# A change to a kernel

A Trainium2 kernel in raw Bass. Each change is traced through the code before it is run; then its result is given, and at the end why.

## The inputs

From the reference program:

~~~python
D_MODEL = 1024
BATCH = 1
SEQ = 1024
DEPTH = 1
DEC_BATCH = 1
DEC_SEQ = 32
PAST_LEN = 1024
CHUNK = 64
EPS = 1e-6
D_CONV = D_MODEL
CONV_W = 3
N_HEADS = 8
HEAD_DIM = 64
V_DIM = 2 * HEAD_DIM
QK_WIDTH = N_HEADS * 2 * HEAD_DIM
ATTN_WIDTH = N_HEADS * V_DIM
ROPE_THETA = 10000.0
Q_BLOCK = 128
IN_SPLITS = [D_CONV, 2 * D_CONV, 3 * D_CONV,
             3 * D_CONV + QK_WIDTH,
             3 * D_CONV + 2 * QK_WIDTH,
             3 * D_CONV + 2 * QK_WIDTH + ATTN_WIDTH]
IN_WIDTH = 3 * D_CONV + 2 * QK_WIDTH + ATTN_WIDTH + 2 * D_MODEL
N_KEYS = 128
N_EXPERTS = N_KEYS * N_KEYS
PEER_HEADS = 8
PEER_TOPK = 16
D_KEY = 256
PEER_BLOCK = 128
kernel_name = 'hybrid_conv_diffattn_peer_stream_step'
_drawn_inputs = setup_inputs
def setup_inputs(seed: int = 0) -> dict:
    key = jax.random.key(seed)
    ks = jax.random.split(key, 24)
    L = DEPTH
    nrm = lambda k, shape, scale: jax.random.normal(k, shape, jnp.float32) * scale
    return {
        'x_prompt': nrm(ks[0], (BATCH, SEQ, D_MODEL), 1.0),
        'x_sample': nrm(ks[1], (DEC_BATCH, DEC_SEQ, D_MODEL), 1.0),
        'cache_k': nrm(ks[2], (L, DEC_BATCH, PAST_LEN, N_HEADS, 2, HEAD_DIM), 1.0),
        'cache_v': nrm(ks[3], (L, DEC_BATCH, PAST_LEN, N_HEADS, V_DIM), 1.0),
        'state_conv': nrm(ks[4], (L, DEC_BATCH, CONV_W - 1, D_CONV), 1.0),
        'norm1_g': 1.0 + nrm(ks[5], (L, D_MODEL), 0.02),
        'w_in': nrm(ks[6], (L, D_MODEL, IN_WIDTH), D_MODEL ** -0.5),
        'b_gate': nrm(ks[7], (L, 2, D_MODEL), 0.02),
        'conv_w': nrm(ks[8], (L, CONV_W, D_CONV), CONV_W ** -0.5),
        'q_norm_g': 1.0 + nrm(ks[9], (L, HEAD_DIM), 0.02),
        'k_norm_g': 1.0 + nrm(ks[10], (L, HEAD_DIM), 0.02),
        'lam_q1': nrm(ks[11], (L, HEAD_DIM), 0.1),
        'lam_k1': nrm(ks[12], (L, HEAD_DIM), 0.1),
        'lam_q2': nrm(ks[13], (L, HEAD_DIM), 0.1),
        'lam_k2': nrm(ks[14], (L, HEAD_DIM), 0.1),
        'subln_g': 1.0 + nrm(ks[15], (L, V_DIM), 0.02),
        'w_conv_out': nrm(ks[16], (L, D_CONV, D_MODEL), D_CONV ** -0.5),
        'w_attn_out': nrm(ks[17], (L, ATTN_WIDTH, D_MODEL), ATTN_WIDTH ** -0.5),
        'w_o': nrm(ks[18], (L, D_MODEL, D_MODEL), D_MODEL ** -0.5),
        'norm2_g': 1.0 + nrm(ks[19], (L, D_MODEL), 0.02),
        'peer_wq': nrm(ks[20], (L, D_MODEL, PEER_HEADS * D_KEY), D_MODEL ** -0.5),
        'peer_q_g': 1.0 + nrm(ks[21], (L, D_KEY), 0.02),
        'peer_subkeys': nrm(ks[22], (L, 2, N_KEYS, D_KEY // 2), (D_KEY // 2) ** -0.5),
        'peer_u': nrm(jax.random.fold_in(ks[23], 0), (L, N_EXPERTS, D_MODEL), D_MODEL ** -0.5),
        'peer_v': nrm(jax.random.fold_in(ks[23], 1), (L, N_EXPERTS, D_MODEL), PEER_HEADS ** -0.5),
    }
def setup_inputs(seed=0):
    import zlib
    import numpy as np
    out = dict(_drawn_inputs(seed))
    spreads = {}
    factors = {'b_gate': 4.938, 'q_norm_g': 3.45, 'subln_g': 9.822, 'norm2_g': 4.022, 'peer_q_g': 11.8}
    for name, (base, spread) in spreads.items():
        noise = np.random.default_rng([zlib.crc32(name.encode()), seed]).standard_normal(out[name].shape)
        drawn = base * np.exp(spread * noise) if base else spread * noise
        out[name] = __import__('jax').numpy.asarray(drawn.astype(out[name].dtype))
    for name, factor in factors.items():
        out[name] = (out[name] * factor).astype(out[name].dtype)
    return out
~~~

## The kernel

This version passes the check below. Parts that the changes do not touch are left out, as marked.

~~~python
from contextlib import ExitStack
import numpy as np
# ... lines 3 to 8 stand in the diff
AX = mybir.AxisListType
ds = bass.ds
P = 128
D = 1024
DC = D // P
SEQ, DEC = 1024, 32
ROWS = SEQ + DEC
NT = SEQ // P
PAST = 1024
HEADS = 8
HD = 64
VD = 128
CHUNK = 64
EPS = 1e-6
# ... lines 23 to 27 left out
TOPK = 16
# ... lines 29 to 31 left out
SLOTS = PH * TOPK
RING = 8
WRING = 6
QUAD = 4
DIAGS = 8
# ... lines 37 to 54 left out
def rows_of(t):
    return DEC if isinstance(t, int) and t == NT else P
# ... lines 57 to 64 left out
def build_norm1(nc, A, keep):
    with ExitStack() as ctx:
        def sb(name, shape, dt=F32):
            return ctx.enter_context(nc.sbuf_tensor("n1_" + name, shape, dt))
        s = semaphores(ctx, nc, "n1", "gain consts x_in0 x_in1 x_in2 sq_done re_done r_done xn_done tr_done ident_done lam_d lam_e ahead")
# ... lines 70 to 83 left out
        ps = [ctx.enter_context(nc.psum_tensor(f"n1_ps{b}", [P, 2, 512], F32)) for b in range(FIRST)]
# ... lines 85 to 120 left out
        def _(pool):
            ident = keep["ident"]
# ... lines 123 to 131 left out
                nc.gpsimd.tensor_tensor(rr[:, b:b + 1], rr[:, b:b + 1], keep["mhalf"][:, 0:1],
                                        ALU.pow).then_inc(s["r_done"], 1)
# ... lines 134 to 160 left out
        def _(pe):
            pe.wait_ge(s["ident_done"], 1)
            for b in range(FIRST):
                pe.wait_ge(s["xn_done"], b + 1)
                for c in range(DC):
                    last = nc.tensor.transpose(ps[b][:, c // 4, c % 4 * P:(c % 4 + 1) * P], xn[:, b, c * P:(c + 1) * P],
# ... lines 167 to 201 left out
def half_of(b):
    return slice(b * P // 2, (b + 1) * P // 2)
# ... lines 204 to 212 left out
def build_tail(nc, A, keep):
    with ExitStack() as ctx:
        def sb(name, shape, dt=F32):
            return ctx.enter_context(nc.sbuf_tensor("tl_" + name, shape, dt))
# ... lines 217 to 223 left out
        landed = [ctx.enter_context(nc.semaphore(f"tl_landed{k}")) for k in range(RING)]
# ... lines 225 to 229 left out
        ring = [parts(keep["mix"] if k < 4 else ringx, k % 4 * 2 * D, 2, D) for k in range(RING)]
# ... lines 231 to 247 left out
        X = parts(u1, 5216, 3, D)
# ... lines 249 to 259 left out
        U = sb("U", [P, NMAX + 4])
        Y = sb("Y", [P, NMAX + 2])
        cw = sb("cw", [P, 3, DC])
# ... lines 263 to 271 stand in the diff
        ones = sb("ones", [P, 1])
        bg = sb("bg", [P, 2, DC])
        gq = sb("gq", [P, 2])
# ... lines 275 to 299 stand in the diff
        hg = sb("hg", [P, TOPK])
        hw = sb("hw", [P, TOPK])
        dg = sb("dg", [P, DIAGS, P // 2])
        eye = sb("eye", [P, P // 2])
        ps = ctx.enter_context(nc.psum_tensor("tl_ps", [P, 8, 512], F32))
        acc = ps[:, 0:2, :].rearrange("p a b -> p (a b)")
        quarters = [(b, h) for h in range(2) for b in range(2)]
        ident, ut = keep["ident"], keep["ut"]
# ... lines 308 to 313 left out
        def rows_in(ap, t):
            return ap[t * P:t * P + rows_of(t), :]
# ... lines 316 to 323 left out
        def keys_of_unit(rb, par, rows, i, t):
# ... lines 325 to 359 left out
        def _(sp):
# ... lines 361 to 402 left out
            def attend(rb):
# ... lines 404 to 414 left out
                    sp.wait_ge(s[f"kt_out{par}"], 8 * DC * rb)
                    sp.wait_ge(s[f"v_out{par}"], 8 * DC * rb)
                load_prior_keys(g0)
# ... lines 418 to 424 stand in the diff
                for h in range(DC - 1):
                    g = g0 + h
                    load_prior_keys(g + 1)
# ... lines 428 to 439 left out
            def load_x(rb):
# ... lines 441 to 445 left out
                for i, t in enumerate(BLOCKS[rb][2]):
                    sp.dma_start(X[:rows_of(t), i, :], x_rows(t)).then_inc(s["x_in"], 16)
# ... lines 448 to 450 left out
            for e in range(3):
                sp.dma_start(rest_in[e], x_rows(3 + e)).then_inc(n_in[e], 16)
# ... lines 453 to 455 left out
            sp.dma_start(g2b[:], A["norm2_g"].to_broadcast([P, D])).then_inc(s["gain"], 16)
            attend(0)
            for rb in range(PASSES):
                tiles = BLOCKS[rb][2]
                if rb:
                    attend(rb)
                for m in range(-CONV[rb], MID):
                    if m == 45:
# ... lines 464 to 472 stand in the diff
                    if m == 50 and rb + 1 < PASSES:
                        if rb == 0:
                            sp.wait_ge(s["rope_out"], 16)
# ... lines 476 to 482 left out
                    if m == 8 and rb + 1 == PASSES:
                        sp.wait_ge(s["y_done"], 3 * DC)
                        with nc.allow_non_contiguous_dma(reason="two rows of state, channels in partitions"):
                            for j in range(2):
                                for k, name in enumerate(("conv_prompt", "conv_sample")):
# ... lines 488 to 494 stand in the diff
                sp.wait_ge(s[f"v_out{par}"], stored_keys(3 * DC - 1))
            sp.wait_ge(s["y_out"], 32 * NT + 16)
        @block.gpsimd
        def _(pool):
            nc.gpsimd.memset(ones[:], 1.0)
            nc.gpsimd.memset(ssx[:], 1.0)
            nc.gpsimd.memset(sel[:], 0.0)
            nc.gpsimd.memset(eye[:], 0.0)
            nc.gpsimd.iota(iou[:], pattern=[[1, TOPK]], base=0, channel_multiplier=0)
            pool.drain()
            nc.gpsimd.tensor_copy(iot[:], iou[:])
            pool.drain()
            pool.sem_inc(s["setup"], 1)
            for q in range(4):
                nc.gpsimd.affine_select(out=sel[:], in_=sel[:], compare_op=ALU.not_equal, fill=1.0, base=-DEC * q,
                                        pattern=[[-1, DEC]], channel_multiplier=1)
# ... lines 511 to 516 left out
            def norms():
                for e in range(6):
# ... lines 519 to 521 left out
                    nc.gpsimd.tensor_scalar(rn[:n, e:e + 1], ssn[:n, e:e + 1], EPS, None, ALU.add).then_inc(s["n_re"], 1)
                    pool.wait_ge(s["n_re"], e + 1)
                    nc.gpsimd.tensor_tensor(rn[:n, e:e + 1], rn[:n, e:e + 1], keep["mhalf"][:n, 0:1], ALU.pow).then_inc(s["n_rd"], 1)
                    if e < 3:
                        yield norm_at(e, 2.5)
                        pool.wait_ge(s["n_xn"], e + 1)
                        pool.dma_start(rest_in[e][:rows_of(6 + e), :], x_rows(6 + e)).then_inc(n_in[e + 3], 16)
            def attend(rb):
                for u in range(-3, 3 * DC + 1):
                    (h, i), before = divmod(u, 3), divmod(u - 1, 3)
                    base = i * PERIOD
                    if u > 0:
# ... lines 534 to 536 left out
                        nc.gpsimd.tensor_scalar(ro[:n, w % 2:w % 2 + 1], so[:n, w % 2:w % 2 + 1], EPS, None,
                                                ALU.add).then_inc(s["ro_e"], 1)
                        pool.wait_ge(s["ro_e"], w + 1)
                        nc.gpsimd.tensor_tensor(ro[:n, w % 2:w % 2 + 1], ro[:n, w % 2:w % 2 + 1], keep["mhalf"][:n, 0:1],
                                                ALU.pow).then_inc(s["ro_d"], 1)
                    if h + 1 < DC:
# ... lines 543 to 545 left out
                        nc.gpsimd.tensor_scalar(rr4[:n, j % 2, :], ss4[:n, j % 2, :], EPS, None, ALU.add).then_inc(s["rr_e"], 1)
                        pool.wait_ge(s["rr_e"], j + 1)
                        nc.gpsimd.tensor_tensor(rr4[:n, j % 2, :], rr4[:n, j % 2, :], keep["mhalf"][:n, 0:4],
                                                ALU.pow).then_inc(s["rr_d"], 1)
            def middle(rb):
                conv, ends, turn = plan(rb)
                tiles = BLOCKS[rb][2]
                for i, t in enumerate(tiles):
# ... lines 554 to 560 stand in the diff
                    pair = slice(2 * quad, 2 * quad + 2)
                    nc.gpsimd.tensor_tensor(rq[:, 3 * rb:3 * rb + 3, pair], qse[:, :, pair], keep["mhalf"][:, 0:6].rearrange("p (i h) -> p i h", h=2),
                                            ALU.pow).then_inc(s["rq_done"], 1)
            def gather(q):
# ... lines 565 to 567 left out
                if q >= RING:
                    if npe(q + 1 - RING) > npe(q - RING):
                        pool.wait_ge(s["used_pe"], npe(q + 1 - RING))
                    else:
                        pool.wait_ge(s["used_dve"], ndve(q + 1 - RING))
                nc.gpsimd.indirect_dma_start(
                    out=ring[q % RING].rearrange("p a d -> p (a d)"), out_offset=None, in_=A["peer_uv"],
                    in_offset=bass.IndirectOffsetOnAxis(ap=idx[:, table(t), k:k + 1], axis=0)).then_inc(landed[q % RING], 16)
# ... lines 576 to 585 left out
        def _(pe):
            def norms():
                for e in range(6):
# ... lines 589 to 593 left out
                    for c in range(DC):
                        last = nc.tensor.transpose(ps[:, c // 4, c % 4 * P:c % 4 * P + n], rest_xn[e % 2][:n, c * P:(c + 1) * P],
                                                   ident[:n, :n])
                    last.then_inc(s["n_tr"], 1)
            def landed_block(b):
                pe.wait_ge(l_in[b % WRING], 16 * (b // WRING + 1))
            def attend(rb):
                col, nr, tiles = BLOCKS[rb]
                xn = xn0 if rb == 0 else xnr
                def score(g, i, components):
# ... lines 604 to 613 left out
                    rows = [slice(c * HD, (c + 1) * HD) for c in range(2)]
                    keys = [keys_of_unit(rb, par, rows[c], i, t) for c in range(2)]
                    for j, (k, _) in enumerate(keys[0]):
                        for c in components:
                            src = keys[c][j][1]
                            last = nc.tensor.matmul(scores(t, n, c)[:, k:k + src.shape[1]], qTh[rows[c], par, i * P:i * P + n], src,
# ... lines 620 to 622 left out
                def project(g, i):
# ... lines 624 to 628 left out
                    for c in range(DC):
# ... lines 630 to 639 left out
                        last = nc.tensor.matmul(o, xn[:, c, i * P:i * P + n], w[:, :, c, :], start=(c == 0), stop=(c == DC - 1))
                    last.then_inc(s["pj_done"], 1)
                def turn_weights(g, i, first, last_block):
# ... lines 643 to 650 left out
                    for k in range(first, last_block):
                        m = min(P, nk - k * P)
                        o = ps[:m, 7, k * DEC:(k + 1) * DEC] if t == NT else ps[:, 7, k % 4 * P:(k % 4 + 1) * P]
                        last = nc.tensor.transpose(o, pr[:n, 0, k * P:k * P + m], ident[:n, :n])
                    last.then_inc(s["at_d"], 1)
                def weigh_values(g, i):
# ... lines 657 to 665 left out
                    for k in range(blocks):
# ... lines 667 to 671 left out
                        last = nc.tensor.matmul(ps[:n, 7, 0:VD], aT[:m, k * n:(k + 1) * n], v, start=(k == 0), stop=(k == blocks - 1))
# ... lines 673 to 689 left out
                def conv_block(cc, k):
                    for c in range(DC):
# ... lines 692 to 699 left out
                        last = nc.tensor.matmul(ps[:, (3, 5, 3)[k], 0:nr], w[:, c, :], xn[:, c, 0:nr], start=(c == 0), stop=(c == DC - 1))
# ... lines 701 to 744 left out
            def middle(rb):
# ... lines 746 to 749 left out
                def small(qb):
# ... lines 751 to 755 left out
                    for i in range(3):
                        nc.tensor.matmul(ps[:, 4 + qb % 3, 3 * P + i:3 * P + i + 1], qsq[:, qb % 3, i * P:(i + 1) * P], ones[:],
                                         start=True, stop=True, skip_group_check=True)
                        last = nc.tensor.matmul(ps[:, 4 + qb % 3, i * P:(i + 1) * P], qT[:, qb % 3, i * P:(i + 1) * P],
# ... lines 760 to 764 left out
                for j in range(CONV[rb]):
                    cc, k = divmod(j, 3)
                    for c in range(DC):
# ... lines 768 to 775 left out
                        last = nc.tensor.matmul(ps[:, 2 + 3 * (cc % 2) + k, 0:n], w[:, c, :], xnr[:, c, 0:n], start=(c == 0), stop=(c == DC - 1))
                    last.then_inc(s["z_done"], 1)
                for j in range(32):
                    cc, k = divmod(j, 4)
                    for c in range(DC):
# ... lines 781 to 791 left out
                        last = nc.tensor.matmul(ps[:, 2 + k, 0:n], w[:, c, :], src[k][:, c, 0:n], start=(c == 0), stop=(c == DC - 1))
                    last.then_inc(s["z_done"], 1)
                for c in range(DC):
                    for i, t in enumerate(tiles):
                        m = rows_of(t)
                        for h in range(2):
# ... lines 798 to 802 left out
                            last = nc.tensor.matmul(ps[:m, 2 + 2 * i + h, :], mixT[:, c, i * P:i * P + m],
                                                    low_block(keep, (base + 32 + c) % WRING)[:, h * 512:(h + 1) * 512],
                                                    start=(c == 0), stop=(c == DC - 1))
                    last.then_inc(s["z_done"], 1)
                for i, t in enumerate(tiles):
                    m = rows_of(t)
                    for h in range(2):
                        yield turn + 1 + i + h / 2
                        if h == 0:
                            pe.wait_ge(s["xn_done"], 3 * rb + i + 1)
                        for c in range(4 * h, 4 * h + 4):
                            last = nc.tensor.transpose(ps[:, 2 + 2 * i + h, c % 4 * P:c % 4 * P + m], X[:m, i, c * P:(c + 1) * P],
                                                       ident[:m, :m])
                    last.then_inc(s["xt_done"], 1)
                for qb in range(2 * PH):
                    for c in range(DC):
# ... lines 819 to 826 left out
                        last = nc.tensor.matmul(ps[:, 2 + qb % 2, 0:n], w[:, c, :], xT[:, c, 0:n], start=(c == 0), stop=(c == DC - 1))
                    last.then_inc(s["z_done"], 1)
# ... lines 829 to 833 left out
            def weigh(q):
                t, k = divmod(q, SLOTS)
                pe.wait_ge(s["dg_done"], npe(q) + 1)
                if k == 0 and t:
                    pe.wait_ge(s["part_done"], t)
                elif k == 0:
                    pe.wait_ge(s["n_cp"], 6)
                for b, h in quarters:
                    rows = half_of(b)
                    last = nc.tensor.matmul(ps[half_of(h), b, :], dg[rows, npe(q) % DIAGS, :],
                                            ring[q % RING][rows, 1, h * 512:(h + 1) * 512], start=k == 0,
                                            stop=t == NT and k == DEC - 1, skip_group_check=True)
                last.then_inc(s["used_pe"], 1)
            def add_start(t):
                pe.wait_ge(s["xa_in"], 16 * (t + 1))
                if ndve((t + 1) * SLOTS):
# ... lines 850 to 856 stand in the diff
            first = 0
            for q in range(START, LAST):
                for step in steps:
# ... lines 860 to 864 left out
                        add_start(at // SLOTS)
                first = max(q - LAG + 1, 0)
            pe.wait_ge(s["sel_done"], 1)
# ... lines 868 to 874 stand in the diff
        def _(act):
            def norms():
                for e in range(6):
# ... lines 878 to 880 left out
                    nc.scalar.activation(u1[:n, 0:D], rest_in[e % 3][:n, :], ACT.Square, scale=D ** -0.5,
                                         accum_out=ssn[:n, e:e + 1]).then_inc(s["n_sq"], 1)
                    act.drain()
            def norms_kept():
                for e in range(6):
# ... lines 886 to 888 left out
                    for k in range(2):
                        last = nc.scalar.copy(normed(e)[:, 4 * k:4 * k + 4], ps[:, k, :].rearrange("p (c r) -> p c r", c=4)[:, :, 0:n])
                    last.then_inc(s["n_cp"], 1)
            def attend(rb):
# ... lines 893 to 902 left out
                def keep_weights(g, i, half):
# ... lines 904 to 907 left out
                    if t == NT:
                        nc.scalar.copy(aT[:, 0:DC * DEC], ps[:, 7, 0:DC * DEC])
                        nc.scalar.copy(aT[:DEC, DC * DEC:(DC + 1) * DEC], ps[:DEC, 7, DC * DEC:(DC + 1) * DEC]).then_inc(s["at_c"], 1)
                    else:
                        cols = min(t + 1, 4) * P if half == 0 else (t - 3) * P
                        nc.scalar.copy(aT[:, half * 512:half * 512 + cols], ps[:, 7, 0:cols]).then_inc(s["at_c"], 1)
# ... lines 914 to 918 left out
                def keep_out(g, i):
                    n = rows_of(tiles[i])
                    act.wait_ge(s["to_d"], 3 * g + i + 1)
                    act.wait_ge(s["tq_d"], min(3 * g + i + 4, 3 * DC * (rb + 1)))
                    nc.scalar.copy(oT[:, g % DC, i * P:i * P + n], ps[:, 6, 3 * P:3 * P + n]).then_inc(s["ot_c"], 1)
                def keep_value(g, i):
# ... lines 925 to 931 stand in the diff
                    nc.scalar.copy(Vown[:n, par, i, :], ps[:n, 6, 2 * P:3 * P]).then_inc(s["v_cp"], 1)
                    if j:
                        act.wait_ge(s["ss_d"], j)
                    nc.scalar.activation(sq[:n], ps[:n, 6, 0:2 * P], ACT.Square, scale=HD ** -0.5).then_inc(s["sq_d"], 1)
                def keep_heads(g, i):
# ... lines 937 to 940 left out
                    nc.scalar.copy(qTh[:, par, i * P:i * P + n], ps[:, 6, 0:n])
                    nc.scalar.copy(kTown[:, par, i * P:i * P + n], ps[:, 6, P:P + n]).then_inc(s["tq_c"], 1)
                def store_heads(g):
# ... lines 944 to 948 left out
                    for name, src, done in (("k", kf, f"k_out{par}"), ("v", Vown, f"v_out{par}")):
                        act.dma_start(A[name + "_prompt"][col:col + full * P, cols].rearrange("(t p) n -> p t n", p=P),
                                      src[:, par, 0:full, :]).then_inc(s[done], 16)
                        if rb == 2:
                            act.dma_start(A[name + "_sample"][:, cols], src[:DEC, par, 2, :]).then_inc(s[done], 16)
# ... lines 954 to 956 left out
                for u in range(-3, 3 * DC + 1):
# ... lines 958 to 984 left out
                    if here:
                        if i == 0 and rb == 0:
# ... lines 987 to 990 left out
                            nc.scalar.copy(Cb[:, 0:nr], ps[:, 3, 0:nr]).then_inc(s["c_done"], 1)
# ... lines 992 to 994 left out
            def middle(rb):
# ... lines 996 to 1014 left out
                for i, t in enumerate(tiles):
                    m = rows_of(t)
                    yield ends[39] + 3 + i
                    if rb and i == 0:
                        act.wait_ge(s["r_done"], 3 * rb)
                    act.wait_ge(s["x_done"], 3 * rb + i + 1)
                    nc.scalar.activation(ps[:m, 2 + 2 * i:4 + 2 * i, :].rearrange("p a b -> p (a b)"), X[:m, i, :], ACT.Square,
                                         scale=D ** -0.5, accum_out=ssx[:m, i:i + 1]).then_inc(s["sq_done"], 1)
# ... lines 1023 to 1031 left out
                for qb in range(2 * PH):
# ... lines 1033 to 1040 left out
                    if full < n:
                        nc.scalar.activation(qsq[:, qb % 3, full:].rearrange("p (a b) -> p a b", b=DEC), spread(z[:, full:n]),
                                             ACT.Square, scale=256 ** -0.5)
                        nc.scalar.copy(qT[:, qb % 3, full:].rearrange("p (a b) -> p a b", b=DEC), spread(z[:, full:n]))
                    act.drain().then_inc(s["qt_done"], 1)
                    act.sem_inc(s["a_used"], 1)
            def exps():
                for u, (t, h0, nh) in enumerate(UNITS):
# ... lines 1049 to 1051 left out
            def slot(q):
                t, k = divmod(q, SLOTS)
                j = k % TOPK
# ... lines 1055 to 1059 left out
                gate = nc.scalar.activation(hw[:, j:j + 1], hg[:, j:j + 1], ACT.Copy, scale=gw[:, table(t), k:k + 1])
                if by_dve(q):
                    gate.then_inc(s["hw_done"], 1)
                else:
                    act.drain()
                    if npe(q) >= DIAGS:
                        act.wait_ge(s["used_pe"], npe(q) - DIAGS + 1)
# ... lines 1067 to 1080 stand in the diff
                t, k = divmod(q, SLOTS)
                for step in steps:
# ... lines 1083 to 1107 stand in the diff
        def _(dve):
            def find_tops(rb, qb):
                src = [ps[:, 4 + qb % 3, i * P:(i + 1) * P] for i in range(3)]
                dve.wait_ge(s["sm_done"], 16 * rb + qb + 1)
# ... lines 1112 to 1124 left out
                if qb % 4 == 3:
                    pair, sums = slice(qb // 2 - 1, qb // 2 + 1), sums_of(qb // 4)
                    nc.vector.scalar_tensor_tensor(out=qse[:, :, pair], in0=sums[:, :, :, 0], scalar=EPS, in1=sums[:, :, :, 1],
                                                   op0=ALU.add, op1=ALU.add).then_inc(s["qss_done"], 1)
            def choose(t, h, slot):
                i = t % 3
                nc.vector.tensor_tensor(cand[:].rearrange("p (i j) -> p i j", i=TOPK),
# ... lines 1132 to 1205 left out
            def norms():
                for e in range(6):
# ... lines 1208 to 1212 left out
                    nc.vector.scalar_tensor_tensor(out=rest_xn[e % 2][:n, :], in0=rest_in[e % 3][:n, :], scalar=rn[:n, e:e + 1],
                                                   in1=keep["gain1"][:n, :], op0=ALU.mult, op1=ALU.mult).then_inc(s["n_xn"], 1)
            def attend(rb):
                col, nr, tiles = BLOCKS[rb]
                def row_max(g, i, components):
                    t, w = tiles[i], 3 * g + i
                    n, nk = rows_of(t), key_count(t)
                    for c in components:
# ... lines 1221 to 1225 left out
                        nc.vector.tensor_reduce(mx[:n, w % 2, c:c + 1], sc[:, 0:nk], AX.X, ALU.max)
                        dve.drain()
                        nc.vector.tensor_scalar(nb[:n, w % 2, c:c + 1], mx[:n, w % 2, c:c + 1], -QKS, None,
                                                ALU.mult).then_inc(s["mx_d"], 1)
                def difference(g, i):
# ... lines 1231 to 1235 left out
                    nc.vector.scalar_tensor_tensor(out=rl[:n, :], in0=rz[:n, w % 2, 1:2], scalar=keep["neglam"][:n, 0:1],
                                                   in1=Z[:n, w % 2, 0:1], op0=ALU.mult, op1=ALU.mult)
                    nc.vector.tensor_scalar(rs[:n, w % 2:w % 2 + 1], rz[:n, w % 2, 0:1], VD ** -0.5, None, ALU.mult)
                    dve.drain()
                    nc.vector.scalar_tensor_tensor(out=pr[:n, 0, 0:nk], in0=pr[:n, 1, 0:nk], scalar=rl[:n, 0:1],
                                                   in1=pr[:n, 0, 0:nk], op0=ALU.mult, op1=ALU.add).then_inc(s["df_d"], 1)
                def mean_square(g, i):
                    n, j = rows_of(tiles[i]), 3 * g + i
                    dve.wait_ge(s["sq_d"], j + 1)
                    nc.vector.tensor_reduce(ss4[:n, j % 2, :], sq[:n].rearrange("p (a d) -> p a d", d=HD), AX.X,
                                            ALU.add).then_inc(s["ss_d"], 1)
                def rotate(g, i):
                    n, j, half = rows_of(tiles[i]), 3 * g + i, HD // 2
                    dve.wait_ge(s["sq_d"], j + 1)
# ... lines 1250 to 1256 stand in the diff
                    nc.vector.tensor_tensor(a4, q4, table[:n, 0:2].unsqueeze(2).to_broadcast(whole), ALU.mult)
                    nc.vector.tensor_tensor(b4[:, :, :, 0:half], q4[:, :, :, half:HD],
                                            table[:n, 2:4, 0:half].unsqueeze(2).to_broadcast(part), ALU.mult)
                    nc.vector.tensor_tensor(b4[:, :, :, half:HD], q4[:, :, :, 0:half],
                                            table[:n, 2:4, half:HD].unsqueeze(2).to_broadcast(part), ALU.mult).then_inc(s["qn_d"], 1)
                    dve.drain()
                    nc.vector.tensor_tensor(qn[:n], t1[:n], t2[:n], ALU.add)
                def scale_heads(g, i):
# ... lines 1265 to 1271 left out
                    for k, dst in enumerate((qf[:n, i, :], kf[:n, par, i, :])):
                        last = nc.vector.tensor_tensor(dst.rearrange("p (c d) -> p c d", d=HD),
                                                       qn[:n, k * P:(k + 1) * P].rearrange("p (c d) -> p c d", d=HD),
                                                       rr4[:n, j % 2, 2 * k:2 * k + 2].unsqueeze(2).to_broadcast([n, 2, HD]), ALU.mult)
                    last.then_inc(s["qf_d"], 1)
                def keep_product(g, i):
# ... lines 1278 to 1281 left out
                    nc.vector.tensor_tensor(on[:n, :], ps[:n, 7, 0:VD], keep["subg"][:n, :], ALU.mult).then_inc(s["op_d"], 1)
                def norm_out(g, i):
# ... lines 1284 to 1286 left out
                    nc.vector.tensor_scalar(on[:n, :], on[:n, :], ro[:n, w % 2:w % 2 + 1], rz[:n, w % 2, 0:1], ALU.mult, ALU.mult).then_inc(s["on_d"], 1)
                def conv_product(cc):
# ... lines 1289 to 1291 left out
                    nc.vector.tensor_tensor(U[:, 2:2 + nr], ps[:, 5, 0:nr], Cb[:, 0:nr], ALU.mult).then_inc(s["u_done"], 1)
                    dve.drain()
                def conv_taps(cc):
# ... lines 1295 to 1302 left out
                    nc.vector.tensor_tensor(cvT[:, cc, 0:nr], ps[:, 3, 0:nr], Y[:, 0:nr], ALU.mult).then_inc(s["y_done"], 1)
# ... lines 1304 to 1333 left out
            def middle(rb):
# ... lines 1335 to 1340 left out
                for cc in range(CONV[rb] // 3):
# ... lines 1342 to 1348 left out
                    for a, b, shift in segs:
                        last = nc.vector.tensor_tensor(U[:, 2 + a + shift:2 + b + shift], ps[:, banks + 1, a:b], Cb[:, a:b], ALU.mult)
                    last.then_inc(s["u_done"], 1)
# ... lines 1352 to 1365 left out
                    for a, b, shift in segs:
                        last = nc.vector.tensor_tensor(cvT[:, cc, a:b], ps[:, banks + 2, a:b], Y[:, a + shift:b + shift], ALU.mult)
                    last.then_inc(s["y_done"], 1)
                for cc in range(DC):
                    for k in range(2):
# ... lines 1371 to 1373 left out
                        nc.vector.tensor_tensor(M[:, k, 0:n], ps[:, 3 + 2 * k, 0:n], G[:, k, 0:n], ALU.mult).then_inc(s["d_used"], 1)
                    dve.drain()
                    nc.vector.tensor_tensor(mixT[:, cc, 0:n], M[:, 0, 0:n], M[:, 1, 0:n], ALU.add).then_inc(s["mix_done"], 1)
                    dve.drain()
                for i, t in enumerate(tiles):
# ... lines 1379 to 1382 left out
                    nc.vector.tensor_tensor(X[:m, i, :], ps[:m, 2 + 2 * i:4 + 2 * i, :].rearrange("p a b -> p (a b)"), X[:m, i, :],
                                            ALU.add).then_inc(s["x_done"], 1)
                for i, t in enumerate(tiles):
# ... lines 1386 to 1392 stand in the diff
                    if rb == 0 and i == 0:
# ... lines 1394 to 1410 stand in the diff
                t, k = divmod(q, SLOTS)
                dve.wait_ge(s["hw_done"], ndve(q) + 1)
# ... lines 1413 to 1420 stand in the diff
            dve.wait_ge(s["setup"], 1)
            nc.vector.drain().then_inc(s["setup"], 1)
            steps = [started(norms())] + [started(part(rb)) for rb in range(PASSES) for part in (attend, middle)] + [started(routing())]
# ... lines 1424 to 1426 left out
            for q in range(LAST):
                t, k = divmod(q, SLOTS)
                if q == NT * SLOTS:
                    for p in range(4):
                        quad = slice(p * DEC, (p + 1) * DEC)
                        nc.vector.tensor_copy(idx[quad, 1, 0:DEC], idx[quad, 0, quad])
                        nc.vector.tensor_copy(gw[quad, 1, 0:DEC], gw[quad, 0, quad])
                    nc.vector.drain().then_inc(s["idx_ready"], 1)
                    dve.sem_inc(s["gw_done"], 1)
                dot(q)
                for step in steps:
                    advance(step, q)
# ... lines 1439 to 1449 stand in the diff
        def sb(name, shape, dt=F32):
            return ctx.enter_context(nc.sbuf_tensor(name, shape, dt))
        keep = {"ut": sb("ut", [P, DC, 2]), "ident": sb("ident", [P, P]), "mhalf": sb("mhalf", [P, 8]),
                "mix": sb("mix", [P, DC * ROWS]), "ringx": sb("ringx", [P, (RING - 4) * 2 * D]), "low": sb("low", [P, WRING * D]),
                "subg": sb("subg", [P, VD]), "neglam": sb("neglam", [P, 1])}
        keep["xnT"] = parts(keep["mix"], 0, DC, 3 * P)
        keep["gain1"] = keep["mix"][:, DC * ROWS - 3 * D:DC * ROWS - 2 * D]
# ... lines 1457 to 1461 left out
OUTPUTS = {"y_prompt": ((1, SEQ, D), (1, SEQ, D)),
           "y_sample": ((1, DEC, D), (1, DEC, D)),
# ... lines 1464 to 1466 left out
           "k_sample": ((DEC, D), (1, 1, DEC, HEADS, 2, HD)),
           "v_sample": ((DEC, D), (1, 1, DEC, HEADS, VD)),
# ... lines 1469 to 1498 left out
def program(nc, in_arrays):
    A = {}
    for name, a in in_arrays.items():
# ... lines 1502 to 1509 stand in the diff
    build(nc, A)
def kernel(**inputs):
    import concourse.bacc as bacc
# ... lines 1513 to 1522 left out
~~~

## The check

Each version is built for the chip and then run in the instruction-level simulator with its race detector on. The run must end, and the outputs must be finite and agree with the reference within bounds. A version can fail by a data race, a semaphore race, a deadlock, NaN or inf, wrong values, a read of memory that it has not written, or a refusal by the build. The simulator fills memory that was never written with NaN and refuses most reads of bytes that still belong to an earlier tile.

## Change 1, to the kernel above

~~~diff
--- before.py
+++ after.py
@@ -3,6 +3,7 @@
 import concourse.bass as bass
 from concourse import mybir
 F32 = mybir.dt.float32
+BF16 = mybir.dt.bfloat16
 U32 = mybir.dt.uint32
 ALU = mybir.AluOpType
 ACT = mybir.ActivationFunctionType
@@ -263,9 +264,9 @@
         st = sb("st", [P, DC, 2])
         ends_out = sb("ends_out", [P, 4, DC])
         g2b = sb("g2b", [P, D])
-        xb = sb("xb", [P, 2, D])
-        xa = sb("xa", [P, D])
-        rest_in = [xb[:, 0, :], xb[:, 1, :], xa[:]]
+        xb = sb("xb", [P, D])
+        xa = sb("xa", [P, 2, D])
+        rest_in = [xa[:, 0, :], xa[:, 1, :], xb[:]]
         rest_xn = [keep["mix"][:, DC * ROWS - (2 - k) * D:DC * ROWS - (1 - k) * D] for k in range(2)]
         n_in = [s[f"n_in{e}"] for e in range(6)]
         ssn, rn = sb("ssn", [P, 6]), sb("rn", [P, 6])
@@ -275,25 +276,25 @@
         skT = sb("skT", [P, 2, NKEYS])
         sel = sb("sel", [P, DEC])
         ssx = sb("ssx", [P, 3])
-        rx = sb("rx", [P, 3])
+        rx = sb("rx", [P, NT + 1])
         qss = sb("qss", [P, 3, 2 * PH])
         qse = sb("qse", [P, 3, PH])
         rq = sb("rq", [P, NT + 1, PH])
         rest = sb("rest", [P, 3, NKEYS])
         tops = sb("tops", [P, 3, 2 * PH, TOPK])
         itop = sb("itop", [P, 3, 2 * PH, TOPK], U32)
-        itf = sb("itf", [P, 4, 2, TOPK])
+        itf = sb("itf", [P, 4, 2, TOPK], BF16)
         cand = sb("cand", [P, TOPK * TOPK])
         cand2 = sb("cand2", [P, TOPK * TOPK])
         best = sb("best", [P, 4, TOPK])
         pick = sb("pick", [P, 4, TOPK], U32)
         pk = sb("pk", [P, 2, 4 * TOPK], U32)
-        pf = sb("pf", [P, 2, 4, TOPK])
-        oh = sb("oh", [P, 4, TOPK, TOPK])
+        pf = sb("pf", [P, 2, 4, TOPK], BF16)
+        oh = sb("oh", [P, 4, TOPK, TOPK], BF16)
         e01 = sb("e01", [P, 2, 4, TOPK])
         gs = sb("gs", [P, 4])
         iou = sb("iou", [P, TOPK], U32)
-        iot = sb("iot", [P, TOPK])
+        iot = sb("iot", [P, TOPK], BF16)
         idx = sb("idx", [P, 2, SLOTS], U32)
         gw = sb("gw", [P, 2, SLOTS])
         hd = sb("hd", [P, TOPK])
@@ -418,7 +419,7 @@
                 load_prior_values(g0)
                 if rb == 2:
                     sp.wait_ge(s["x1_out"], 96)
-                    sp.wait_ge(s["xs_out"], 96)
+                    sp.wait_ge(s["xn_done"], 6)
                     load_cache_keys(g0)
                     load_cache_values(g0)
                 load_heads(g0 + 1)
@@ -464,9 +465,9 @@
                         for i, t in enumerate(tiles):
                             sp.wait_ge(s["x_done"], 3 * rb + i + 1)
                             sp.dma_start(rows_in(A["x1"], t), X[:rows_of(t), i, :]).then_inc(s["x1_out"], 16)
-                        for i, t in enumerate(tiles):
-                            sp.wait_ge(s["xn_done"], 3 * rb + i + 1)
-                            sp.dma_start(rows_in(A["xs"], t), X[:rows_of(t), i, :]).then_inc(s["xs_out"], 16)
+                        if NT in tiles:
+                            sp.wait_ge(s["xn_done"], NT + 1)
+                            sp.dma_start(A["xs"], X[:DEC, 2, :]).then_inc(s["xs_out"], 16)
                     load_mid(BASE[rb] + CONV[rb] + m)
                     if m == 8:
                         load_x(rb)
@@ -488,7 +489,7 @@
                                     sp.dma_start(A[name][j].rearrange("(c p) -> p c", p=P),
                                                  ends_out[:, 2 * k + j, :]).then_inc(s["cvo_out"], 16)
             sp.wait_ge(s["acc_done"], NT + 2)
-            sp.dma_start(A["y_sample"][0], xb[:DEC, 1, :]).then_inc(s["y_out"], 16)
+            sp.dma_start(A["y_sample"][0], xb[:DEC, :]).then_inc(s["y_out"], 16)
             sp.wait_ge(s["cvo_out"], 64)
             for par in range(2):
                 sp.wait_ge(s[f"k_out{par}"], stored_keys(3 * DC - 1))
@@ -554,7 +555,7 @@
                     n = rows_of(t)
                     yield turn - 2 + i / 2 + POOL_LAG
                     pool.wait_ge(s["se_done"], 3 * rb + i + 1)
-                    nc.gpsimd.tensor_tensor(rx[:n, i:i + 1], rx[:n, i:i + 1], keep["mhalf"][:n, 0:1], ALU.pow).then_inc(s["r_done"], 1)
+                    nc.gpsimd.tensor_tensor(rx[:n, t:t + 1], rx[:n, t:t + 1], keep["mhalf"][:n, 0:1], ALU.pow).then_inc(s["r_done"], 1)
                 for quad in range(4):
                     yield ends[43 + 4 * quad] + (3 + POOL_LAG if rb or quad else 3)
                     pool.wait_ge(s["qss_done"], 4 * rb + quad + 1)
@@ -850,7 +851,7 @@
                     pe.wait_ge(s["used_dve"], ndve((t + 1) * SLOTS))
                 for b, h in quarters:
                     rows = half_of(b)
-                    last = nc.tensor.matmul(ps[half_of(h), b, :], ident[rows, rows], xa[rows, h * 512:(h + 1) * 512],
+                    last = nc.tensor.matmul(ps[half_of(h), b, :], ident[rows, rows], xa[rows, t % 2, h * 512:(h + 1) * 512],
                                             start=False, stop=True, skip_group_check=True)
                 last.then_inc(s["summed"], 1)
             steps = [started(norms())] + [started(part(rb)) for rb in range(PASSES) for part in (attend, middle)]
@@ -868,7 +869,7 @@
             pe.wait_ge(s["acc_done"], NT + 1)
             for b in range(2):
                 for h in range(2):
-                    last = nc.tensor.matmul(ps[:DEC, 2 + h, :], sel[half_of(h), :], xb[half_of(h), 1, b * 512:(b + 1) * 512],
+                    last = nc.tensor.matmul(ps[:DEC, 2 + h, :], sel[half_of(h), :], xb[half_of(h), b * 512:(b + 1) * 512],
                                             start=b == 0, stop=b == 1)
             last.then_inc(s["fin_d"], 1)
         @block.scalar
@@ -925,7 +926,7 @@
                     n, j, par = rows_of(tiles[i]), 3 * g + i, g % 2
                     if rb and i == 0 and g % DC == 0:
                         act.wait_ge(s["x1_out"], 48 * rb)
-                        act.wait_ge(s["xs_out"], 48 * rb)
+                        act.wait_ge(s["xn_done"], 3 * rb)
                     if i == 0 and g >= 2:
                         act.wait_ge(s[f"v_out{par}"], stored_keys(g - 2))
                     act.wait_ge(s["pj_done"], j + 1)
@@ -1067,14 +1068,11 @@
                     nc.scalar.activation(dg[:, npe(q) % DIAGS, :], eye[:], ACT.Copy, scale=hw[:, j:j + 1]).then_inc(s["dg_done"], 1)
             def load_x1(t):
                 act.wait_ge(s["x1_out"], 48 * (t // 3 + 1))
-                act.dma_start(xa[:rows_of(t)], rows_in(A["x1"], t)).then_inc(s["xa_in"], 16)
-            def load_row(t):
-                act.wait_ge(s["xs_out"], 48 * (t // 3 + 1))
-                if t < NT:
-                    act.dma_start(xb[:, t % 2, :], rows_in(A["xs"], t)).then_inc(s["xb_in"], 16)
-                else:
-                    for q in range(4):
-                        act.dma_start(xb[q * DEC:(q + 1) * DEC, t % 2, :], rows_in(A["xs"], t)).then_inc(s["xb_in"], 16)
+                act.dma_start(xa[:rows_of(t), t % 2, :], rows_in(A["x1"], t)).then_inc(s["xa_in"], 16)
+            def load_sample():
+                act.wait_ge(s["xs_out"], 16)
+                for q in range(4):
+                    act.dma_start(X[q * DEC:(q + 1) * DEC, 0, :], A["xs"]).then_inc(s["xb_in"], 16)
             act.wait_ge(s["consts"], 80)
             steps = [started(norms()), started(norms_kept()), started(exps())] + [started(part(rb)) for rb in range(PASSES) for part in (attend, middle)]
             for q in range(START, LAST):
@@ -1083,25 +1081,25 @@
                     advance(step, q)
                 if q == -6:
                     act.wait_ge(s["sel_done"], 1)
-                    load_row(0)
                     load_x1(0)
                 if q < 0:
                     continue
                 if q >= ACT_LAG:
                     slot(q - ACT_LAG)
                 if k == 64 and t < NT:
-                    load_row(t + 1)
+                    if t:
+                        act.wait_ge(s["y_out"], 32 * t)
+                    load_x1(t + 1)
+                    if t + 1 == NT:
+                        load_sample()
                 if k == 0 and t:
                     act.wait_ge(s["summed"], t)
-                    nc.scalar.copy(xa[:], acc).then_inc(s["part_done"], 1)
+                    nc.scalar.copy(xa[:, (t - 1) % 2, :], acc).then_inc(s["part_done"], 1)
                     act.drain().then_inc(s["acc_done"], 1)
                     act.wait_ge(s["acc_done"], t)
                     for h in range(2):
                         act.dma_start(A["y_prompt"][0, (t - 1) * P:t * P, h * 512:(h + 1) * 512].rearrange("(b r) c -> r b c", b=2),
-                                      xa[half_of(h), :].rearrange("p (b c) -> p b c", b=2)).then_inc(s["y_out"], 16)
-                if k == 6 and t:
-                    act.wait_ge(s["y_out"], 32 * t)
-                    load_x1(t)
+                                      xa[half_of(h), (t - 1) % 2, :].rearrange("p (b c) -> p b c", b=2)).then_inc(s["y_out"], 16)
             for q in range(LAST - ACT_LAG, LAST):
                 slot(q)
         @block.vector
@@ -1250,7 +1248,6 @@
                     if rb and i == 0 and g % DC == 0:
                         dve.wait_ge(s["rope_in"], 16 * rb)
                         dve.wait_ge(s["x1_out"], 48 * rb)
-                        dve.wait_ge(s["xs_out"], 48 * rb)
                     table = angles(rb, i)
                     q4, a4, b4 = [ap.rearrange("p (a c d) -> p a c d", a=2, d=HD) for ap in (ps[:n, 6, 0:2 * P], t1[:n], t2[:n])]
                     whole, part = [n, 2, 2, HD], [n, 2, 2, half]
@@ -1386,7 +1383,7 @@
                     m = rows_of(t)
                     yield turn - 2 + i / 2
                     dve.wait_ge(s["sq_done"], 3 * rb + i + 1)
-                    nc.vector.tensor_scalar(rx[:m, i:i + 1], ssx[:m, i:i + 1], EPS, None, ALU.add).then_inc(s["se_done"], 1)
+                    nc.vector.tensor_scalar(rx[:m, t:t + 1], ssx[:m, i:i + 1], EPS, None, ALU.add).then_inc(s["se_done"], 1)
                 for i, t in enumerate(tiles):
                     m = rows_of(t)
                     yield turn + i
@@ -1394,17 +1391,23 @@
                         dve.wait_ge(s["gain"], 16)
                     dve.wait_ge(s["r_done"], 3 * rb + i + 1)
                     dve.wait_ge(s["x1_out"], 48 * rb + 48)
-                    nc.vector.scalar_tensor_tensor(out=X[:m, i, :], in0=X[:m, i, :], scalar=rx[:m, i:i + 1], in1=g2b[:m],
+                    nc.vector.scalar_tensor_tensor(out=X[:m, i, :], in0=X[:m, i, :], scalar=rx[:m, t:t + 1], in1=g2b[:m],
                                                    op0=ALU.mult, op1=ALU.mult).then_inc(s["xn_done"], 1)
                 for qb in range(2 * PH):
                     yield (ends[41 + qb] if qb < 2 * PH - 1 else ends[MID - 1] + 2) + 1
                     find_tops(rb, qb)
             def dot(q):
                 t, k = divmod(q, SLOTS)
-                if k == 0:
-                    dve.wait_ge(s["xb_in"], 16 * (t + 1) if t < NT else 16 * (NT + 4))
+                if k == 0 and t < NT:
+                    dve.drain()
+                    dve.wait_ge(s["xa_in"], 16 * (t + 1))
+                    nc.vector.scalar_tensor_tensor(out=xb[:], in0=xa[:, t % 2, :], scalar=rx[:, t:t + 1], in1=g2b[:],
+                                                   op0=ALU.mult, op1=ALU.mult)
+                    dve.drain()
+                elif k == 0:
+                    dve.wait_ge(s["xb_in"], 64)
                 dve.wait_ge(landed[q % RING], 16 * (q // RING + 1))
-                nc.vector.tensor_tensor_reduce(out=ring[q % RING][:, 0, :], in0=ring[q % RING][:, 0, :], in1=xb[:, t % 2, :],
+                nc.vector.tensor_tensor_reduce(out=ring[q % RING][:, 0, :], in0=ring[q % RING][:, 0, :], in1=xb[:] if t < NT else X[:, 0, :],
                                                scale=1.0, scalar=0.0, op0=ALU.mult, op1=ALU.add,
                                                accum_out=hd[:, k % TOPK:k % TOPK + 1]).then_inc(s["dots_done"], 1)
             def add_row(q):
@@ -1413,8 +1416,8 @@
                 dve.wait_ge(s["xa_in"], 16 * (t + 1))
                 if ndve(q):
                     dve.wait_ge(s["used_dve"], ndve(q))
-                nc.vector.scalar_tensor_tensor(out=xa[:], in0=ring[q % RING][:, 1, :], scalar=hw[:, k % TOPK:k % TOPK + 1],
-                                               in1=xa[:], op0=ALU.mult, op1=ALU.add).then_inc(s["used_dve"], 1)
+                nc.vector.scalar_tensor_tensor(out=xa[:, t % 2, :], in0=ring[q % RING][:, 1, :], scalar=hw[:, k % TOPK:k % TOPK + 1],
+                                               in1=xa[:, t % 2, :], op0=ALU.mult, op1=ALU.add).then_inc(s["used_dve"], 1)
             dve.wait_ge(s["consts"], 80)
             for c in range(2):
                 nc.vector.tensor_scalar(skT[:, c, :], skT[:, c, :], gq[:, c:c + 1], None, ALU.mult)
@@ -1439,11 +1442,11 @@
                 if q >= 2 and by_dve(q - 2):
                     add_row(q - 2)
             dve.wait_ge(s["used_pe"], npe(LAST))
-            nc.vector.tensor_copy(xb[:, 1, :], acc[:, :])
+            nc.vector.tensor_copy(xb[:, :], acc[:, :])
             nc.vector.drain().then_inc(s["acc_done"], 1)
             dve.wait_ge(s["xa_in"], 16 * (NT + 1))
             dve.wait_ge(s["fin_d"], 1)
-            nc.vector.tensor_tensor(xb[:DEC, 1, :], ps[:DEC, 2:4, :].rearrange("p a b -> p (a b)"), xa[:DEC, :], ALU.add)
+            nc.vector.tensor_tensor(xb[:DEC, :], ps[:DEC, 2:4, :].rearrange("p a b -> p (a b)"), xa[:DEC, NT % 2, :], ALU.add)
             nc.vector.drain().then_inc(s["acc_done"], 1)
 def build(nc, A):
     with ExitStack() as ctx:
@@ -1502,8 +1505,8 @@
         A[name] = nc.dram_tensor(f"in_{name}", a.shape, mybir.dt.from_np(a.dtype), kind="ExternalInput").ap()
     for name, (shape, _) in OUTPUTS.items():
         A[name] = nc.dram_tensor(f"out_{name}", shape, F32, kind="ExternalOutput").ap()
-    for name in ("x1", "xs"):
-        A[name] = nc.dram_tensor(f"{name}_rows", (ROWS, D), F32, kind="Internal").ap()
+    for name, rows in (("x1", ROWS), ("xs", DEC)):
+        A[name] = nc.dram_tensor(f"{name}_rows", (rows, D), F32, kind="Internal").ap()
     A["xn_t"] = nc.dram_tensor("xn_t", (P, DC, ROWS - 6 * P), F32, kind="Internal").ap()
     A["rope"] = nc.dram_tensor("rope_rows", (P, NT + 1, 4, HD), F32, kind="Internal").ap()
     A["kt"] = nc.dram_tensor("kt_rows", (DC, P, SEQ), F32, kind="Internal").ap()
~~~

### Trace

1. The hunks, in order.
- `BF16` is added.
- `xb` becomes [P, D], `xa` becomes [P, 2, D], and `rest_in` becomes xa0, xa1, xb.
- `rx` becomes [P, 9]; `itf`, `pf`, `oh`, `iot` become bf16.
- SP `attend(2)` waits `xn_done` 6 in place of `xs_out` 96.
- At m == 45 only the sample rows go to `xs`, with one increment of 16.
- `y_sample` and the `sel` matmul use the single `xb`.
- Pool and DVE index `rx` by `t`.
- `add_start` reads `xa[rows, t % 2]`.
- ACT `keep_value` waits `xn_done`; DVE `rotate` loses its `xs_out` wait.
- `load_row` becomes `load_sample`, into `X[:, 0, :]`; `load_x1` moves to k == 64.
- `dot` makes the normed row in `xb` itself; `add_row`, the tail and the size of `xs` follow.

2. Space and shapes. `xb` loses 4096 bytes per partition and `xa` gains 4096; `rx` gains 24 and the bf16 tiles shrink, so the total falls. `xs` is (32, 1024); source `X[:DEC, 2, :]` and destinations `X[q*DEC:(q+1)*DEC, 0, :]` are both 32 by 1024. Four quads cover 128 partitions.

3. bf16 values. `iot` holds 0..15, written by `tensor_copy(iot[:], iou[:])` on Pool. `pf` comes from pick positions in a 256-entry table split by 16, and `itf` from indices below 128. Integers up to 256 are exact in bf16, and multiples of 128 up to 127*128 are as well. Does a bf16 sum appear? A sum of `oh` with one nonzero term would have `e01`, still F32, as its natural output. The lines that use these are left out, so no refusal can be shown. The Trainium skill (VectorE) says the engine computes in FP32 internally, so bf16 operands give the same comparisons.

4. `norms` with the new `rest_in`. e = 0..5 use xa0, xa1, xb, xa0, xa1, xb. SP fills e = 0..2 and Pool refills after `n_xn` e+1. At q = -6, ACT calls `load_x1(0)` into xa0. Could DVE still be reading xa0 for e = 3? The old code overwrote `xb[:, 0]` and `xa` at the same point behind the same `sel_done` wait, and ACT's own `norms_kept` copies follow `n_tr`, which follows PE transposes of the DVE output. xb is first rewritten by DVE itself, after its own `n_xn` reads and the `dve.drain()` at the top of `dot`'s `k == 0` branch; ACT's Square read of xb comes before `n_sq`, then Pool's `n_rd`, then that DVE instruction. These orders hold.

5. `xa` slots. t = 0, k = 64: `load_x1(1)` to slot 1, no wait, slot 1 only used by norms. t = 1, k = 0: wait `summed` 1, copy acc to slot 0, store, `y_out` reaches 32. t = 1, k = 64: wait `y_out` 32, `load_x1(2)` to slot 0. t = 7, k = 64: wait 224, so tile 6 is stored; `load_x1(8)` writes `xa[:32, 0]`. The tail reads `xa[:DEC, NT % 2, :]`, slot 0. Readers of the old contents: `add_row` is closed by `used_dve` in `add_start`, `add_start` by `summed`, and the DVE read in `dot` comes before the dots that feed the tile's gates. The WAR on each slot closes.

6. `xa_in` with one semaphore for two slots. The Trainium skill (DMA) warns that two DMAs in flight on one semaphore can satisfy the earlier count early. Can loads t and t+1 overlap? Load t+1 is issued at k = 64 of tile t. By then ACT has run slots of tile t, whose gates need dots of tile t, which follow `dve.wait_ge(s["xa_in"], 16 * (t + 1))`. So load t has landed first. This assumes `slot` waits for the dots (its first lines are left out, but `hg` depends on them) and that ACT_LAG is below 64. With ge-waits 16, 32, ..., 144 the nine loads match.

7. `dot` at k == 0. A drain, the wait, the STT writing `xb`, another drain, then `tensor_tensor_reduce` reading `xb`. The Trainium skill (VectorE) says same-engine read-after-write needs a wait; the explicit drain stands there on both sides. `rx[:, t:t+1]` for t < 8 has all 128 rows written, since `rows_of(t)` is P. Pool's pow is ordered by `r_done`, which DVE waits in `middle` before normalising; DVE gets to `dot` of tile t only after its own routing has made the indices that the gather needs, as `landed` demands. `g2b` is covered by the `gain` wait at rb 0. Before `add_row` changes slot t % 2, the STT has read it on the same queue.

8. `xs` and `X`. SP waits `xn_done` 9 and stores `X[:DEC, 2, :]`; the third tile of pass 2 must be NT, and 9 equals 3*2+2+1. ACT waits `xs_out` 16 at q = 960, then overwrites `X[:, 0, :]`. Are earlier readers of tile 6 there finished? The x1 store: `load_x1(8)` just waited `x1_out` 144. PE transposes: ACT's own `qt` copies of pass 2 follow `z_done` blocks after `xt_done`. DVE's norm comes before those transposes through `xn_done`. `u1` may have other uses after pass 2 in left-out lines; none is printed. `xb_in` 64 equals four increments of 16, and `dot` of tile 8 waits for all 64.

9. Removed `xs_out` waits. `X` is overlaid by attention buffers in `u1`, so each wait guarded it. For passes 0 and 1 no `xs` store reads `X` any more. Among the remaining accesses are the x1 store (`x1_out` 48*rb, kept in all three places), the DVE norm (`xn_done` 3*rb on ACT, `xn_done` 6 on SP, own queue on DVE) and the PE transposes. The latter were never ordered by `xs_out`; on ACT `pj_done` and on DVE `sq_d` follow PE's later projections, and on SP the weight-ring loads of `load_mid` follow later blocks. A leftover wait on a larger `xs_out` would hang; the left-out lines show none either way.

10. Deadlock. `load_x1(3)` is now issued at q = 320 and waits `x1_out` 96; formerly `load_row(3)` at that q waited `xs_out` 96, which is met later. `load_x1(8)` and `load_sample` likewise replace a wait for 144. The wait `y_out` 32*t at k = 64 needs only stores issued at k = 0 of that tile. DVE's earlier wait for `xa_in` at k = 0 needs a load from 64 slots before. No cycle forms.

11. Tail. `xb` is overwritten by acc after `used_pe`; its last dot reader, tile 7, is on DVE. `acc_done` goes 8 by ACT, 9, then 10, equal to NT + 2 waited by SP. `sel` reads `xb[half_of(h), ...]`, 64 rows each. It matches.

12. Weighing. No fault is found in the printed lines. The riskiest new access is the load of the sample rows over `X[:, 0, :]`, closed by `act.wait_ge(s["xs_out"], 16)` together with the `x1_out` 144 wait and ACT's own pass-2 order behind PE. What remains open is unseen lines with bf16 operands and unseen uses of `u1`. The forecast is a pass.

Verdict before the run: it passes the check (chance of passing: 77 in 100).

### Result

The version passed the check.

## Why change 1 passed

A near version failed with a data race:

~~~text
RaceCondition: Single-core race (core 0)
WRITE(tl_xb) without proper synchronization with prior op READ(tl_xb) which is DVE instruction #1637, but this WRITE is only synchronized with DVE instructions through #1634.
Prior Instruction I-28423 : DVE TENSOR_TENSOR_REDUCE wait:S[tl_landed7]>=256 out=[dt.float32@ringx_set+6144:[[8192, 128], [1, 1024]], dt.float32@tl_hd_set+15:[[16, 128], [1, 1]]] in=[dt.float32@ringx_set+6144:[[8192, 128], [1, 1024]], dt.float32@tl_xb_set:[[1024, 128], [1, 1024]], 0, 1] isa_opcode=174 verify=True op_name=TENSOR_TENSOR_REDUCE rd1_en=True subdim=0 shape=CustomDveShape.TTSS imm2=0.0 row=1 perf_max=0 stateful=False 
[cut]
~~~

From that version to this one:

~~~diff
--- before.py
+++ after.py
@@ -1400,4 +1400,5 @@
                 t, k = divmod(q, SLOTS)
                 if k == 0 and t < NT:
+                    dve.drain()
                     dve.wait_ge(s["xa_in"], 16 * (t + 1))
                     nc.vector.scalar_tensor_tensor(out=xb[:], in0=xa[:, t % 2, :], scalar=rx[:, t:t + 1], in1=g2b[:],
~~~

The likeliest break is the single `xb`. The kernel before the change kept two halves, `xb[:, t % 2, :]`, filled by DMA half a tile ahead. Now DVE itself rewrites `xb[:]` at `k == 0`, straight after dots that read it.

The near version shows the danger. Its message names a WRITE of `tl_xb` against a READ by instruction #1637, with the write synchronized with DVE only through #1634. The reader is I-28423, `TENSOR_TENSOR_REDUCE`, waiting `tl_landed7` >= 256. By `16 * (q // RING + 1)` that is q // 8 = 15 with q % 8 = 7, so q = 127; `hd` column 15 agrees. The message as cut here does not print the writer; the next DVE write of `xb` in the printed code is the `scalar_tensor_tensor` of q = 128, tile 1, and the one line that differs in the passing version stands in front of it.

`dve.wait_ge(s["xa_in"], 16 * (t + 1))` counts only DMA loads and does not order the earlier dot. The added `dve.drain()` at the top of the branch does. The second `dve.drain()` covers the other direction, from the write to the next dot.

The rule, from the message, is that a DVE write after a DVE read of the same bytes needs explicit ordering. The Trainium skill (VectorE) states the read-after-write case. Behaviour on a chip: not run.

The trace in hindsight. The forecast was right. Step 7 decided it, noting that the `dve.drain()` "stands there on both sides". Steps 7 and 9, though, give DVE queue order ("on the same queue", "own queue on DVE") as what orders a DVE read before a later DVE write, and the near version shows that the check does not accept queue order alone. Step 7 cites the read-after-write rule and does not name the pair that the first drain orders, the dot of q = 127 against the write of `xb` at q = 128. Step 12 ranks the load over `X[:, 0, :]` as riskiest; the near version shows `xb` to be a real risk too. Steps 3, 6, 7, 8 and 9 lean partly on left-out lines of `slot`, the routing, `BLOCKS` and the layout of `u1`. The pass settles the bf16 operands for the build and the values, and the unseen uses of `u1` for the simulator.

To carry over. When a double-buffered tile becomes a single one that DVE itself rewrites, check that an explicit drain or wait stands between the last DVE read and the new write; a semaphore counting a source DMA that was issued before that read does not order that pair.
